# A change to a kernel

A Trainium2 kernel in raw Bass. Each change is traced through the code before it is run; then its result is given, and at the end why.

## The inputs

From the reference program:

~~~python
D_MODEL = 1024
BATCH = 1
SEQ = 256
DEPTH = 2
D_FF = 2816
DN_HEADS = 4
DN_HEAD_DIM = 128
DN_KEY_DIM = DN_HEADS * DN_HEAD_DIM
DN_VAL_DIM = DN_HEADS * DN_HEAD_DIM
DN_CONV = 4
DN_CHUNK = 64
CV_CHANNELS = 512
CV_KERNEL = 31
MLA_HEADS = 4
MLA_Q_LORA = 384
MLA_KV_LORA = 256
MLA_NOPE = 128
MLA_ROPE = 64
MLA_V = 128
ATTN_BLOCK = 128
ROPE_THETA = 10000.0
N_BRANCHES = 3
DEEPNORM_ALPHA = (2 * DEPTH) ** 0.25
DEEPNORM_BETA = (8 * DEPTH) ** -0.25
NORM_EPS = 1e-5
IN_SIZES = (DN_KEY_DIM, DN_KEY_DIM, DN_VAL_DIM, DN_VAL_DIM, DN_HEADS, DN_HEADS,
            2 * CV_CHANNELS, MLA_Q_LORA, MLA_KV_LORA, MLA_ROPE, N_BRANCHES * D_MODEL)
D_IN = sum(IN_SIZES)
N_MIXERS = 2
CONV_WIDTH = 3
ATTN_GROUPS = ((128, 1), (512, 4), (2048, 16))
N_GROUPS = len(ATTN_GROUPS)
HEADS_PER_GROUP = 5
HEAD_DIM = 64
ATTN_WIDTH = N_GROUPS * HEADS_PER_GROUP * HEAD_DIM
N_EXPERTS = 8
TOP_K = 2
D_FF_EXPERT = 2816
RMS_EPS = 1e-6
N_EVEN = (DEPTH + 1) // 2
N_ODD = DEPTH // 2
def setup_inputs(seed=0):
    out = dict(first_inputs(seed))
    for name, value in second_inputs(seed + 1).items():
        if name != "x":
            out[name + "_2"] = value
    return out
def setup_inputs(seed=0):
    import zlib
    import numpy as np
    out = dict(_drawn_inputs(seed))
    spreads = {}
    factors = {'b_gate': 8.0,
     'dn_a_log': 2.888,
     'dn_norm_w': 18.223,
     'cv_glu_b': 7.794,
     'cv_dw_b': 6.033,
     'cv_ln_g': 8.0,
     'cv_ln_b': 8.0,
     'cv_b_pw2': 4.579,
     'mla_q_norm_w': 8.0,
     'mla_kv_norm_w': 8.0}
    for name, (base, spread) in spreads.items():
        noise = np.random.default_rng([zlib.crc32(name.encode()), seed]).standard_normal(out[name].shape)
        drawn = base * np.exp(spread * noise) if base else spread * noise
        out[name] = jnp.asarray(drawn.astype(out[name].dtype))
    for name, factor in factors.items():
        out[name] = (out[name] * factor).astype(out[name].dtype)
    return out
~~~

## The kernel

This version passes the check below. Parts that the changes do not touch are left out, as marked.

~~~python
from contextlib import ExitStack
import numpy as np
import concourse.bass as bass
from concourse import mybir
F32 = mybir.dt.float32
F32R = mybir.dt.float32r
I32 = mybir.dt.int32
ALU = mybir.AluOpType
ACT = mybir.ActivationFunctionType
AX = mybir.AxisListType
P = 128
SEQ, D, DEPTH = 256, 1024, 2
TT = SEQ // P
KD = D // P
FF, FSTEP = 2816, 256
NS = FF // FSTEP
FB = FSTEP // P
HEADS, HD, CHUNK = 4, 128, 64
CV, TAPS = 512, 31
CB = CV // P
QL, KVL, NOPE, ROPE, VD = 384, 256, 128, 64, 128
HALF = ROPE // 2
QB, KVB = QL // P, KVL // P
ALPHA = (2 * DEPTH) ** 0.25
LN_EPS, RMS_EPS, L2_EPS = 1e-5, 1e-6, 1e-6
MLA_SCALE = (NOPE + ROPE) ** -0.5
DN_SCALE = HD ** -0.5
MASKED = -1e30
C_Z, C_GLU, C_CQ, C_KR, C_GATE = 1536, 2056, 3080, 3720, 3784
PANEL = 512
GATE_PANELS = 3 * D // PANEL
AH, AD, AG, AJ = 15, 64, 3, 5
AW = AH * AD
A_SCALE = AD ** -0.5
DILATIONS = (1, 4, 16)
NE = 8
ITEMS = 16
MOD_UNITS = 12
MOD_COLS = 3 * D // MOD_UNITS
FFN_LAYER = 2 * NS
MIX_USES = 20
LN_LAYER = 3
ROW_GATE, ROW_CONV, ROW_GLU, ROW_DWB, ROW_LNG, ROW_LNB, ROW_PW, ROW_QN, ROW_KVN, ROWS = (
    0, 24, 72, 80, 84, 88, 92, 100, 103, 105)
TWO_PI = 2 * np.pi
ROUND = 1.5 * 2.0 ** 23
PI_A = 6.28125
PI_B = float((np.array(TWO_PI - PI_A, np.float32).view(np.int32) & np.int32(-4096)).view(np.float32))
PI_C = float(np.float32(TWO_PI - PI_A - PI_B))
PI_SAFE = 3.1415925
MIXER_PANELS = (
# ... lines 52 to 63 left out
SECOND_PANELS = (
# ... lines 65 to 71 left out
PANEL_WORDS = max(sum(-(-rows // P) * cols for _, rows, cols in [(m, r, c) for m, _, r, _, c in pieces])
                  for _, pieces in MIXER_PANELS + SECOND_PANELS)
def landed(use):
    return 16 * sum(len(MIXER_PANELS[u][1]) for u in range(use % 2, use + 1, 2))
LANDED_LAYER = [landed(MIX_USES - 2), landed(MIX_USES - 1)]
def landed_second(use):
    return DEPTH * LANDED_LAYER[use % 2] + 16 * sum(len(SECOND_PANELS[u][1]) for u in range(use % 2, use + 1, 2))
def build(nc, a, out):
    with ExitStack() as ctx:
        def sb(name, shape, dt=F32):
            return ctx.enter_context(nc.sbuf_tensor(name, shape, dt))
        def sem(name):
            return ctx.enter_context(nc.semaphore(name))
        def v3(tile, at, *dims):
            n = int(np.prod(dims))
            piece = tile[:, at:at + n]
            if len(dims) == 1:
                return piece
            names = "abcd"[:len(dims)]
            return piece.rearrange(f"p ({' '.join(names)}) -> p {' '.join(names)}", **dict(zip(names, dims)))
# ... lines 92 to 97 left out
        H = sb("H", [P, TT, D])
        HT = sb("HT", [P, KD, SEQ])
        ffn_tmp = sb("ffn_tmp", [P, 2 * FB * SEQ])
        row_g = sb("row_g", [P, D])
        row_b = sb("row_b", [P, D])
# ... lines 103 to 116 left out
        mod_col = sb("mod_col", [P, 2 * DEPTH * 24])
        mod_bias = sb("mod_bias", [P, P])
# ... lines 119 to 123 left out
        moments = sb("moments", [P, TT, 2])
        spread = sb("spread", [P, TT, 2])
# ... lines 126 to 129 left out
        banks = ctx.enter_context(nc.psum_tensor("banks", [P, 8, 512], F32))
# ... lines 131 to 134 left out
        def parts(at, step, *dims):
            return [v3(ffn_arena, at + j * step, *dims) for j in range(2)]
        gate_parts, up_parts, down_parts = parts(6144, 2048, KD, FSTEP), parts(10240, 2048, KD, FSTEP), parts(14336, 2048, FB, D)
        x_parts, unit_parts = parts(2048, 2048, KD, SEQ), parts(0, 512, FB, SEQ)
# ... lines 139 to 240 left out
        setup_in, setup_row = sem("setup_in"), sem("setup_row")
# ... lines 242 to 247 left out
        x_high, x_low = sem("x_high"), sem("x_low")
        unit_ready, unit_turned, unit_high = sem("unit_ready"), sem("unit_turned"), sem("unit_high")
        silu_done, act_ready, mod_used = sem("silu_done"), sem("act_ready"), sem("mod_used")
        mod_summed, mod_col_done = sem("mod_summed"), sem("mod_col_done")
        panel_in = [sem("panel0_in"), sem("panel1_in")]
        panel_used = sem("panel_used")
        norm_in, param_in = sem("norm_in"), sem("param_in")
        var_ready, std_ready, norm_done = sem("var_ready"), sem("std_ready"), sem("norm_done")
        turned, ht_ready = sem("turned"), sem("ht_ready")
# ... lines 257 to 296 left out
        def _(sp):
            def row(ap):
                return ap.to_broadcast([P, ap.shape[-1]])
            def columns(s):
                return slice(s * FSTEP, (s + 1) * FSTEP) if isinstance(s, int) else bass.ds(s * FSTEP, FSTEP)
            def gate_load(gate, n, s):
                sp.wait_ge(gate_low, n + s + 1)
                sp.dma_start(gate_w[:], gate[:, :, columns(s % NS if isinstance(s, int) else s)]).then_inc(gate_in, 16)
            def up_load(up, n, s):
                sp.wait_ge(up_low, n + s + 1)
                sp.dma_start(up_w[:], up[:, :, columns(s % NS if isinstance(s, int) else s)]).then_inc(up_in, 16)
            def down_load(down, n, s):
                sp.wait_ge(down_low, n + s + 1)
                blocks = slice(s * FB, (s + 1) * FB) if isinstance(s, int) else bass.ds(s * FB, FB)
                sp.dma_start(down_w[:], down[:, blocks, :]).then_inc(down_in, 16)
            def ffn_loads(gate, up, down, n, mod=None, extra=None):
                def mod_load(s):
                    if mod is not None:
                        source, m = mod
                        sp.wait_ge(mod_used, m * MOD_UNITS + s + 1)
                        sp.dma_start(mod_w, source[:, :, columns(s)]).then_inc(mod_in, 16)
# ... lines 318 to 333 left out
            def by_k(ap):
                return ap.rearrange("(k p) n -> p k n", p=P)
            def of_layer(name, l):
                w = a[name][bass.ds(l, 1)]
                return w.rearrange("o (k p) n -> p (o k) n", p=P)
# ... lines 339 to 352 left out
            def norm_loads(which, l):
                sp.dma_start(row_g[:], row(a[which + "_g"][bass.ds(l, 1), :])).then_inc(norm_in, 16)
                sp.dma_start(row_b[:], row(a[which + "_b"][bass.ds(l, 1), :])).then_inc(norm_in, 16)
            def param_loads(l):
                def to(at, n, name, pat, **kw):
                    sp.dma_start(rows[at:at + n, 0, :], a[name][bass.ds(l, 1)].rearrange(pat, **kw)).then_inc(param_in, 16)
                to(ROW_GATE, 24, "b_gate", "o (b p) -> (o b) p", p=P)
                to(ROW_CONV, 48, "dn_conv_w", "o j (b p) -> (o j b) p", p=P)
# ... lines 361 to 367 left out
                sp.dma_start(rows[0:TAPS * CB, 1, :],
                             a["cv_dw_w"][bass.ds(l, 1)].rearrange("o j (b p) -> (o j b) p", p=P)).then_inc(param_in, 16)
                sp.dma_start(norm_row[:], row(a["dn_norm_w"][bass.ds(l, 1), :])).then_inc(param_in, 16)
                sp.dma_start(head_rows[:, 0:HEADS], row(a["dn_a_log"][bass.ds(l, 1), :])).then_inc(param_in, 16)
                sp.dma_start(head_rows[:, HEADS:], row(a["dn_dt_bias"][bass.ds(l, 1), :])).then_inc(param_in, 16)
            sp.dma_start(H[:], a["x"][0].rearrange("(t p) d -> p t d", p=P)).then_inc(setup_in, 16)
            sp.dma_start(rows[0:96, 0, :], a["mod_b_2"].rearrange("i j (b p) -> (i j b) p", p=P)).then_inc(setup_row, 16)
            sp.dma_start(rows[96:128, 0, :], a["norm_g_2"].rearrange("i j (b p) -> (i j b) p", p=P)).then_inc(setup_row, 16)
# ... lines 376 to 384 left out
                def first_extra():
                    param_loads(l)
                    norm_loads("ln1", l)
# ... lines 388 to 401 left out
            def expert(i):
                e = sp.value_load(plan[0:1, i:i + 1] if isinstance(i, int) else plan[0:1, bass.ds(i, 1)], min_val=0, max_val=NE - 1)
                return [a[name][0, bass.ds(e, 1)].rearrange("o (k p) n -> p (o k) n", p=P)
                        for name in ("moe_w_gate_2", "moe_w_up_2", "moe_w_down_2")]
# ... lines 406 to 417 left out
                    up_load(up, n, s)
                    down_load(down, n, s - 1)
                gate, up, _ = expert(i + 1)
                gate_load(gate, n, NS)
                up_load(up, n, NS)
                down_load(down, n, NS - 1)
            sp.wait_ge(norm_done, DEPTH * LN_LAYER * TT)
            sp.dma_start(row_b[:], row(a["final_g_2"].rearrange("(o d) -> o d", o=1))).then_inc(norm_in, 16)
            for t in range(TT):
                sp.wait_ge(out_ready, t + 1)
                sp.dma_start(out[0, t * P:(t + 1) * P, :], H[:, t, :]).then_inc(stored, 16)
            sp.wait_ge(stored, 16 * TT)
        @block.gpsimd
        def _(pool):
            def keep(tile, op, pattern, base, step, fill):
                pool.drain()
                nc.gpsimd.affine_select(out=tile, in_=tile, pattern=pattern, compare_op=op, fill=fill, base=base,
                                        channel_multiplier=step)
            for tile, value in ((ident, 0.0), (ones, 1.0), (causal, 0.0), (prefix, 1.0), (strict, 1.0), (same, 1.0),
                                (in_chunk, 0.0), (level, 1.0)):
                nc.gpsimd.memset(tile[:], value)
            nc.gpsimd.memset(glu_pad[:, :, 0:32], 0.0)
            for j in range(HALF):
                nc.gpsimd.memset(small[:, 160 + j:161 + j], float(np.float32(10000.0) ** np.float32(-j / HALF)))
            keep(ident[:], ALU.not_equal, [[-1, P]], 0, 1, 1.0)
            keep(causal[:], ALU.is_ge, [[-1, P]], 0, 1, MASKED)
            keep(prefix[:], ALU.is_ge, [[1, P]], 0, -1, 0.0)
            keep(strict[:], ALU.is_ge, [[-1, P]], -1, 1, 0.0)
            for i in range(6):
                b = 1 << i
                m = P // (2 * b)
                tile = level[:, i, :].rearrange("p (m s r) -> p m s r", s=2, r=b)
                keep(tile, ALU.is_ge, [[-2 * b, m], [0, 2], [0, b]], -b, 1, 0.0)
                keep(tile, ALU.is_ge, [[2 * b, m], [0, 2], [0, b]], 2 * b - 1, -1, 0.0)
            pool.drain()
            nc.gpsimd.memset(prefix[0:CHUNK, CHUNK:], 0.0)
            pool.drain()
            nc.gpsimd.memset(strict[CHUNK:, 0:CHUNK], 0.0)
            pool.drain()
            nc.gpsimd.memset(same[0:CHUNK, CHUNK:], 0.0)
            pool.drain()
            nc.gpsimd.memset(same[CHUNK:, 0:CHUNK], 0.0)
            for half in range(2):
                pool.drain()
                nc.gpsimd.memset(in_chunk[half * CHUNK:(half + 1) * CHUNK, half, :], 1.0)
            pool.drain()
            for i in range(6):
                b = 1 << i
                nc.gpsimd.memset(level[:, i, :].rearrange("p (m s r) -> p m s r", s=2, r=b)[:, :, 1, :], 0.0)
            pool.drain().then_inc(const_ready, 1)
            pool.wait_ge(angle_ready, 1)
            nc.gpsimd.memset(band[:, 0, :, :], 0.0)
            keep(band[:, 0, 1, :], ALU.is_ge, [[1, P]], 0, -1, MASKED)
            for g in range(AG):
                for i in (0, 2):
                    keep(band[:, g, i, :], ALU.is_ge, [[-1, P]], 0, 1, MASKED)
            pool.drain().then_inc(setup_done, 1)
            with pool.Fori(0, DEPTH) as l:
                pool.wait_ge(z_taken, l + 1)
                z = z_tok.rearrange("p t (h v) -> p (t h) v", h=HEADS)
                nc.gpsimd.tensor_tensor(z, z, norm_row[:].rearrange("p (o v) -> p o v", o=1).to_broadcast([P, TT * HEADS, HD]),
                                        ALU.mult).then_inc(z_scaled, 1)
                pool.wait_ge(lower_ready, l + 1)
                for i in range(1, 6):
                    if i > 1:
                        pool.wait_ge(turn_done, l * 10 + 2 * (i - 1))
                    nc.gpsimd.tensor_tensor(part.rearrange("p t h c -> p (t h) c"), lower.rearrange("p t h c -> p (t h) c"),
                                            level[:, i:i + 1, :].to_broadcast([P, TT * HEADS, P]), ALU.mult).then_inc(part_ready, 1)
        EXPERTS_AT = DEPTH * FFN_LAYER + NS
        mm = nc.tensor.matmul
        def turn(out, tile):
            k = tile.shape[0]
            return nc.tensor.transpose(out, tile, ident[0:k, 0:k])
        def split_mm(out, w, x, start, stop):
            mm(out, w[0], x[0], start=start, stop=False)
            mm(out, w[0], x[1], start=False, stop=False)
            return mm(out, w[1], x[0], start=False, stop=stop)
        def ffn_in(bank, weights):
            for f in range(FB):
                for k in range(KD):
                    last = split_mm(banks[:, bank, f * SEQ:(f + 1) * SEQ], [w[:, k, f * P:(f + 1) * P] for w in weights],
                                    [v[:, k, :] for v in x_parts], k == 0, k == KD - 1)
            return last
        def slots_in(bank, weights):
            for k in range(KD):
                last = split_mm(banks[:, bank, 0:FSTEP], [v[:, k, :] for v in slot_x_parts], [w[:, k, :] for w in weights], k == 0, k == KD - 1)
            return last
        def ffn_gate(pe, n, s, ffn_in=ffn_in):
            pe.wait_ge(gate_low, n + s + 2)
            pe.wait_ge(silu_done, n + s + 1)
            ffn_in(4, gate_parts).then_inc(gate_done, 1)
        def ffn_up(pe, n, s, ffn_in=ffn_in):
            pe.wait_ge(up_low, n + s + 2)
            pe.wait_ge(unit_ready, n + s + 1)
            ffn_in(5, up_parts).then_inc(up_done, 1)
        def ffn_down(pe, n, s, first=False, final=False, units=unit_parts, width=SEQ):
            pe.wait_ge(down_low, n + s + 2)
            pe.wait_ge(act_ready, n + s + 1)
            for f in range(FB):
                for t in range(width // P):
                    for c in range(2):
                        last = split_mm(banks[:, 2 * t + c, :], [u[:, f, t * P:(t + 1) * P] for u in units],
                                        [w[:, f, c * 512:(c + 1) * 512] for w in down_parts],
                                        first and f == 0, final and f == FB - 1)
            last.then_inc(down_done, 1)
        def ffn_pe(pe, n, f):
            pe.wait_ge(x_low, f * 2 + 2)
            ffn_gate(pe, n, 0)
            ffn_up(pe, n, 0)
            ffn_gate(pe, n, 1)
            ffn_up(pe, n, 1)
            ffn_down(pe, n, 0, first=True)
            with pe.Fori(2, NS) as s:
                ffn_gate(pe, n, s)
                ffn_up(pe, n, s)
                ffn_down(pe, n, s - 1)
            ffn_down(pe, n, NS - 1, final=True)
        def gather_pe(pe, i):
            pe.wait_ge(pick_ready, i + 1)
            for b in range(KD):
                for t in range(TT):
                    last = mm(banks[:, 6 + b // 4, (b % 4) * P:(b % 4 + 1) * P], x_norm[:, t, b * P:(b + 1) * P], pick[:, t, :],
                              start=t == 0, stop=t == TT - 1)
            last.then_inc(gathered, 1)
        def expert_pe(pe, n, i):
            to = dict(units=slot_unit_parts, width=P)
            def turn_units(s):
                pe.wait_ge(unit_ready, n + s + 2)
                for f in range(FB):
                    last = turn(banks[:, 3, f * P:(f + 1) * P], act_t[:, 0, f * P:(f + 1) * P])
                last.then_inc(unit_turned, 1)
            pe.wait_ge(x_low, (i + FFNS) * 2 + 2)
            ffn_gate(pe, n, 0, slots_in)
            ffn_up(pe, n, 0, slots_in)
# ... lines 552 to 574 left out
                last.then_inc(scattered, 1)
        def mod_pe(pe, m):
            pe.wait_ge(mod_summed, m + 1)
            for b in range(24):
                last = mm(banks[:, 4, b:b + 1], mod_sum[:, b * P:(b + 1) * P], ones[:, 0:1], start=True, stop=True)
            last.then_inc(mod_col_done, 1)
        def turn_h(pe, done=None):
            for t in range(TT):
                if done is not None:
                    pe.wait_ge(norm_done, done + t + 1)
                for half in range(2):
                    for j in range(4):
                        b = 4 * half + j
                        last = turn(banks[:, (6, 4)[t] + half, j * P:(j + 1) * P], H[:, t, b * P:(b + 1) * P])
                    last.then_inc(turned, 1)
        act_fn = nc.scalar.activation
        def panel_high(act, n, s, landed_, done, tile, weights, high):
            act.wait_ge(landed_, (n + s) * 16 + 16)
            act.wait_ge(done, n + s + 1)
            for half in halves(tile):
                act_fn(weights[0][:, half, :], tile[:, half, :], ACT.Copy).then_inc(high, 1)
        def halves(tile):
            k = tile.shape[1] // 2
            return slice(0, k), slice(k, 2 * k)
        def gate_act(act, n, s):
            panel_high(act, n, s, gate_in, gate_done, gate_w, gate_parts, gate_high)
        def up_act(act, n, s):
            panel_high(act, n, s, up_in, up_done, up_w, up_parts, up_high)
        def down_act(act, n, s):
            panel_high(act, n, s, down_in, down_done, down_w, down_parts, down_high)
        def x_high_act(act, x=x_parts, width=SEQ):
            act.drain()
            for half in halves(HT):
                act_fn(x[0][:, half, :], HT[:, half, 0:width], ACT.Copy).then_inc(x_high, 1)
        def silu_act(act, n, s, width):
            act.wait_ge(gate_done, n + s + 2)
            act.wait_ge(unit_ready, n + s + 1)
            act_fn(ffn_tmp[:, 0:width], banks[:, 4, 0:width], ACT.Silu).then_inc(silu_done, 1)
        def ffn_act(act, n):
            def step(s, final=False):
                silu_act(act, n, s, FB * SEQ)
                if not final:
                    gate_act(act, n, s + 1)
                    up_act(act, n, s + 1)
                down_act(act, n, s)
                act.wait_ge(unit_ready, n + s + 2)
                act_fn(unit_parts[0], act_t, ACT.Copy).then_inc(unit_high, 1)
            gate_act(act, n, 0)
            up_act(act, n, 0)
            with act.Fori(0, NS - 1) as s:
                step(s)
            step(NS - 1, True)
        def expert_act(act, n, weigh_act):
            def unit_act(s):
                act.wait_ge(unit_turned, n + s - EXPERTS_AT + 1)
                act_fn(slot_unit_parts[0], banks[:, 3, 0:FSTEP].rearrange("p (f c) -> p f c", f=FB), ACT.Copy).then_inc(unit_high, 1)
            def step(s):
                silu_act(act, n, s, FSTEP)
                if not isinstance(s, int):
                    unit_act(s - 1)
                gate_act(act, n, s + 1)
                up_act(act, n, s + 1)
                down_act(act, n, s)
# ... lines 638 to 642 left out
        def std_act(act, m, eps):
            act.wait_ge(var_ready, m)
            act_fn(spread[:, :, 0], moments[:, :, 1], ACT.Sqrt, bias=eps).then_inc(std_ready, 1)
        def ht_act(act, before):
            for i in range(4):
                t, half = i // 2, i % 2
                act.wait_ge(turned, before + i + 1)
                act_fn(HT[:, 4 * half:4 * half + 4, t * P:(t + 1) * P],
                       banks[:, (6, 4)[t] + half, :].rearrange("p (b c) -> p b c", b=4), ACT.Copy).then_inc(ht_ready, 1)
        tt, ts, stt = nc.vector.tensor_tensor, nc.vector.tensor_scalar, nc.vector.scalar_tensor_tensor
        def wide(ap, *dims):
            if len(dims) == 2:
                return ap.rearrange("p (a o) -> p a o", o=1).to_broadcast([P, *dims])
            return ap.rearrange("p (a b o) -> p a b o", b=dims[1], o=1).to_broadcast([P, *dims])
        def mod_vec(dve, m, j, cols):
            dve.wait_ge(mod_in, (m * MOD_UNITS + j) * 16 + 16)
            ts(mod_sum[:, cols], mod_w[:, 0, :], misc_col[:, 0:1], None, ALU.mult)
            for k in range(1, KD):
                dve.drain()
                stt(mod_sum[:, cols], mod_w[:, k, :], misc_col[:, k:k + 1], mod_sum[:, cols], ALU.mult, ALU.add)
            dve.drain().then_inc(mod_used, 1)
        def panel_low(dve, n, s, high, tile, weights, low):
            for i, half in enumerate(halves(tile)):
                dve.wait_ge(high, (n + s) * 2 + i + 1)
                last = tt(weights[1][:, half, :], tile[:, half, :], weights[0][:, half, :].bitcast(F32), ALU.subtract)
            last.then_inc(low, 1)
        def gate_vec(dve, n, s):
            panel_low(dve, n, s, gate_high, gate_w, gate_parts, gate_low)
        def up_vec(dve, n, s):
            panel_low(dve, n, s, up_high, up_w, up_parts, up_low)
        def down_vec(dve, n, s):
            panel_low(dve, n, s, down_high, down_w, down_parts, down_low)
        def x_low_vec(dve, f, x=x_parts, width=SEQ):
            for i, half in enumerate(halves(HT)):
                dve.wait_ge(x_high, f * 2 + i + 1)
                tt(x[1][:, half, :], HT[:, half, 0:width], x[0][:, half, :].bitcast(F32), ALU.subtract).then_inc(x_low, 1)
        def unit_vec(dve, n, s, width):
            dve.wait_ge(silu_done, n + s + 2)
            dve.wait_ge(up_done, n + s + 2)
            tt(v3(ffn_tmp, FB * SEQ, width), ffn_tmp[:, 0:width], banks[:, 5, 0:width], ALU.mult).then_inc(unit_ready, 1)
        def ffn_vec(dve, n, m=None):
            def step(s, final=False):
                if not final:
                    gate_vec(dve, n, s + 1)
                if m is not None:
                    mod_vec(dve, m, s, slice(s * MOD_COLS, (s + 1) * MOD_COLS) if isinstance(s, int) else bass.ds(s * MOD_COLS, MOD_COLS))
                dve.drain()
                unit_vec(dve, n, s, FB * SEQ)
                if not final:
                    up_vec(dve, n, s + 1)
                down_vec(dve, n, s)
                dve.wait_ge(unit_high, n + s + 1)
                tt(unit_parts[1], act_t, unit_parts[0].bitcast(F32), ALU.subtract).then_inc(act_ready, 1)
            gate_vec(dve, n, 0)
            up_vec(dve, n, 0)
            with dve.Fori(0, NS - 1) as s:
                step(s)
            step(NS - 1, True)
            if m is not None:
                mod_vec(dve, m, NS, slice(NS * MOD_COLS, 3 * D))
                dve.drain().then_inc(mod_summed, 1)
        def expert_vec(dve, n):
            def low_units(s):
                dve.wait_ge(unit_high, n + s + 1)
                tt(slot_unit_parts[1], banks[:, 3, 0:FSTEP].rearrange("p (f c) -> p f c", f=FB), slot_unit_parts[0].bitcast(F32),
                   ALU.subtract).then_inc(act_ready, 1)
            def step(s):
                if not isinstance(s, int):
                    low_units(s - 1)
                gate_vec(dve, n, s + 1)
                unit_vec(dve, n, s, FSTEP)
                up_vec(dve, n, s + 1)
                down_vec(dve, n, s)
            step(0)
            with dve.Fori(1, NS) as s:
                step(s)
            low_units(NS - 1)
        def layer_norm(dve, m, scale, mod=None):
            for t in range(TT):
                stt(H[:, t, :], H[:, t, :], scale, acc[:, t, :], ALU.mult, ALU.add)
            if mod is not None:
                dve.wait_ge(mod_col_done, mod + 1)
                tt(mod_col[:, bass.ds(mod * 24, 24)], banks[:, 4, 0:24], mod_bias[:, bass.ds(mod * 24, 24)], ALU.add)
            dve.drain()
            for t in range(TT):
                for half in range(2):
                    nc.vector.bn_stats(stats[:, t, half, :], H[:, t, half * 512:(half + 1) * 512])
            dve.drain()
            for t in range(TT):
                nc.vector.bn_aggr(moments[:, t, :], stats[:, t, :, :])
            dve.drain().then_inc(var_ready, 1)
            dve.wait_ge(std_ready, m)
            nc.vector.reciprocal(spread[:, :, 1], spread[:, :, 0])
            dve.drain()
            dve.wait_ge(norm_in, m * 32)
            for t in range(TT):
                ts(H[:, t, :], H[:, t, :], moments[:, t, 0:1], spread[:, t, 1:2], ALU.subtract, ALU.mult)
                dve.drain()
                tt(H[:, t, :], H[:, t, :], row_g[:], ALU.mult)
                dve.drain()
                tt(H[:, t, :], H[:, t, :], row_b[:], ALU.add).then_inc(norm_done, 1)
        def mixer_pe(pe, l):
            def panel_ready(use):
                pe.wait_ge(panel_in[use % 2], l * LANDED_LAYER[use % 2] + landed(use))
                return panel[use % 2]
            def pair_bank(i):
                if i >= 4:
                    pe.wait_ge(pair_taken, l * 23 + i - 3)
                return banks[:, 4 + i % 4, :]
            def project(tile, c, bank, half):
                for k in range(KD):
                    last = mm(bank[:, half * SEQ:(half + 1) * SEQ], tile[:, k, c:c + P], HT[:, k, :], start=k == 0, stop=k == KD - 1)
                return last
            def projection(use, first_pair):
                tile = v3(panel_ready(use), 0, KD, PANEL)
                for j in range(2):
                    bank = pair_bank(first_pair + j)
                    for half in range(2):
                        last = project(tile, (2 * j + half) * P, bank, half)
                    last.then_inc(pair_done, 1)
                    if j == 1:
                        pe.drain().then_inc(panel_used, 1)
            pe.wait_ge(param_in, l * 208 + 208)
            pe.wait_ge(ht_ready, l * 12 + 8)
            turn(banks[:, 7, 0:ROWS], rows[0:ROWS, 0, :])
            turn(banks[:, 7, P:P + TAPS * CB], rows[0:TAPS * CB, 1, :]).then_inc(param_turned, 1)
            for use in range(3):
                projection(use, 2 * use)
                if use == 0:
                    pe.wait_ge(param_ready, l + 1)
# ... lines 773 to 891 left out
            def out_pairs(tile, src, kb, j, y, need, count):
                pe.wait_ge(need, count)
                for half in range(2):
                    b = 2 * j + half
                    for k in range(kb):
                        last = mm(banks[:, 4 + j, half * SEQ:(half + 1) * SEQ], tile[:, k, b * P:(b + 1) * P], src[:, k, :],
                                  start=k == 0, stop=k == kb - 1)
                last.then_inc(y_done, 1)
# ... lines 900 to 1019 left out
            def copy(out, src):
                return act_fn(out, src, ACT.Copy)
            def flat(ap):
                return ap.rearrange("p a b -> p (a b)")
            def gate_pair(i):
                act.wait_ge(pair_done, l * 22 + i)
                for half in range(2):
                    b = 2 * (i - 11) + half
                    last = act_fn(gates[:, b, :], banks[:, 4 + i % 4, half * SEQ:(half + 1) * SEQ], ACT.Sigmoid,
                                  bias=pcol[:, ROW_GATE + b:ROW_GATE + b + 1])
                last.then_inc(pair_taken, 1)
# ... lines 1031 to 1169 left out
        def mixer_vec(dve, l):
            def one(ap):
                return ap.rearrange("p (o c) -> p o c", o=1)
            def th(ap):
                return ap.rearrange("p (t h) -> p t h", t=TT)
# ... lines 1175 to 1263 left out
            dve.drain()
            tt(inv8, one(ident[:]).to_broadcast([P, TT * HEADS, P]), inv8, ALU.subtract).then_inc(inv_start, 1)
            for t in range(TT):
                nc.vector.bn_stats(lora_stats[:, t, 0, :], lora[:, t, 0:QL])
# ... lines 1268 to 1277 left out
            for i in range(5):
                for t in range(TT):
# ... lines 1280 to 1283 left out
                    f = inv_t[:, t, :, :].rearrange("p h c -> p (h c)")
                    tt(f, f, banks[:, t, :], ALU.subtract).then_inc(step_done, 1)
                if i < 4:
                    dve.drain()
# ... lines 1288 to 1306 left out
            for c in range(4):
                t, r = c // 2, slice((c % 2) * CHUNK, (c % 2 + 1) * CHUNK)
                if c:
                    dve.wait_ge(read_done, l * 3 + c)
                    tt(v_new[r, t, :, :].rearrange("p h c -> p (h c)"), u_tok[r, t, :, :].rearrange("p h c -> p (h c)"),
                       banks[r, 0, :], ALU.subtract).then_inc(v_new_ready, 1)
                if c < 3:
                    dve.wait_ge(write_done, l * 3 + c + 1)
# ... lines 1315 to 1341 left out
            def merge(j, first_y, first_gate):
                dve.wait_ge(y_done, l * 12 + first_y + j + 1)
                tt(branch, banks[:, 4 + j, :].rearrange("p (a b) -> p a b", a=2), gates[:, first_gate + 2 * j:first_gate + 2 * j + 2, :], ALU.mult)
                dve.drain()
                m = merged[:, 2 * j:2 * j + 2, :]
                tt(m, m, branch, ALU.add).then_inc(y_merged, 1)
                dve.drain()
# ... lines 1349 to 1390 left out
        NORMS = DEPTH * LN_LAYER
        FFN2 = DEPTH * FFN_LAYER
        FFNS = 2 * DEPTH + 1
        PAIRS, TAKEN = DEPTH * 22, DEPTH * 23
        @block.tensor
        def _(pe):
            for s in (gate_done, up_done, down_done):
                pe.drain().then_inc(s, 1)
            pe.drain().then_inc(panel_used, 2)
            pe.wait_ge(const_ready, 1)
            pe.wait_ge(setup_in, 16)
            turn_h(pe)
            pe.wait_ge(setup_row, 112)
            pe.wait_ge(pos_ready, 1)
            turn(banks[:, 0, 0:P], rows[:, 0, :])
            turn(banks[:, 0, P:P + 32], rows[0:32, 1, :])
            turn(banks[:, 0, 160:164], small[0:2 * TT, 192:192 + P]).then_inc(setup_turned, 1)
            pe.wait_ge(col_ready, 1)
            with pe.Fori(0, DEPTH) as l:
                n = l * FFN_LAYER
                ffn_pe(pe, n, l * 2)
                mod_pe(pe, l * 2)
                turn_h(pe, l * 6)
                mixer_pe(pe, l)
                turn_h(pe, l * 6 + 2)
                ffn_pe(pe, n + NS, l * 2 + 1)
                mod_pe(pe, l * 2 + 1)
                turn_h(pe, l * 6 + 4)
            def norm_pe(j):
                pe.wait_ge(norm_done, 2 * (NORMS + 1 + j))
                for q in range(4):
                    for half in range(2):
                        b = 2 * q + half
                        for t in range(TT):
                            last = turn(banks[:, 4 + q, half * SEQ + t * P:half * SEQ + (t + 1) * P], x_norm[:, t, b * P:(b + 1) * P])
                    last.then_inc(turned, 1)
                pe.wait_ge(diag_ready, j + 1)
                for i in range(2):
                    last = mm(banks[:, i, :], ones[:], diag[:, 4 * i:4 * i + 4, :].rearrange("p b c -> p (b c)"), start=True, stop=True)
                last.then_inc(grow_done, 1)
                pe.wait_ge(ht_ready, 4 * (NORMS + 2 + j))
                pe.wait_ge(grow_ready, j + 1)
            def panel_ready(use):
                pe.wait_ge(panel_in[use % 2], landed_second(use))
                return panel[use % 2]
            norm_pe(0)
            for use in range(6):
# ... lines 1438 to 1542 left out
            gather_pe(pe, 0)
            with pe.Fori(0, items) as i:
                expert_pe(pe, EXPERTS_AT + i * NS, i)
        @block.scalar
        def _(act):
            act.drain().then_inc(silu_done, 1)
            ht_act(act, 0)
            act.wait_ge(setup_turned, 1)
            act_fn(mod_bias[:], banks[:, 0, 0:P], ACT.Copy)
            act_fn(misc_col[:, 0:8], banks[:, 0, P:P + 8], ACT.Silu)
            act_fn(misc_col[:, 8:32], banks[:, 0, P + 8:P + 32], ACT.Copy)
            act_fn(small[:, 320:324], banks[:, 0, 160:164], ACT.Copy).then_inc(col_ready, 1)
            act.wait_ge(angle_ready, 1)
            act_fn(sine.rearrange("p s t c -> p (s t c)"), arena[:, 0:P], ACT.Sin)
            act_fn(cosine.rearrange("p s t c -> p (s t c)"), arena[:, P:2 * P], ACT.Sin).then_inc(rope_ready, 1)
            with act.Fori(0, DEPTH) as l:
                n = l * FFN_LAYER
                x_high_act(act)
                ffn_act(act, n)
                std_act(act, l * LN_LAYER + 1, 4 * LN_EPS)
                ht_act(act, l * 12 + 4)
                mixer_act(act, l)
                std_act(act, l * LN_LAYER + 2, LN_EPS)
                ht_act(act, l * 12 + 8)
                x_high_act(act)
                ffn_act(act, n + NS)
                std_act(act, l * LN_LAYER + 3, 4 * LN_EPS)
                ht_act(act, l * 12 + 12)
            def rms_act(j):
                act.wait_ge(var_ready, NORMS + 1 + j)
                for t in range(TT):
                    act_fn(x_norm[:, t, :], H[:, t, :], ACT.Square, accum_out=moments[:, t, 1:2])
                act.drain()
                act_fn(spread[:, :, 0], moments[:, :, 1], ACT.Sqrt, scale=1.0 / D, bias=RMS_EPS).then_inc(std_ready, 1)
            def norm_act(j):
                rms_act(j)
                for q in range(4):
                    act.wait_ge(turned, 4 * (NORMS + 1 + j) + q + 1)
                    for half in range(2):
                        b = 2 * q + half
                        last = act_fn(HT[:, b, :], banks[:, 4 + q, half * SEQ:(half + 1) * SEQ], ACT.Identity,
                                      scale=mod_scale[:, b:b + 1], bias=mod_col[:, 24 * j + b:24 * j + b + 1])
                    last.then_inc(ht_ready, 1)
                act.wait_ge(grow_done, j + 1)
                for i in range(2):
                    last = act_fn(gate_row[:, i * 512:(i + 1) * 512], banks[:, i, :], ACT.Copy)
                last.then_inc(grow_ready, 1)
            norm_act(0)
            for i in range(8):
                act.wait_ge(pair_done, PAIRS + i + 1)
                dst = b_conv if i < 4 else c_conv
                act_fn(dst[:, 2 * (i % 4):2 * (i % 4) + 2, :], banks[:, 4 + i % 4, :].rearrange("p (a b) -> p a b", a=2), ACT.Copy).then_inc(pair_taken, 1)
            norm_act(1)
            x_high_act(act)
            ffn_act(act, FFN2)
            norm_act(2)
            for i in range(12):
# ... lines 1600 to 1602 left out
                dst = a_qk[:, t, use * PANEL:use * PANEL + cols] if i < 8 else a_v[:, t, (use - 4) * cols:(use - 3) * cols]
                act_fn(dst, banks[:, 4 + i % 4, 0:cols], ACT.Copy).then_inc(pair_taken, 1)
            def blocks_act(dst, bank, q):
                if q < 3:
                    return act_fn(dst[:, 2 * q:2 * q + 2, :], banks[:, bank, :].rearrange("p (a b) -> p a b", a=2), ACT.Copy)
                act_fn(dst[:, 6, :], banks[:, bank, 0:SEQ], ACT.Copy)
                return act_fn(dst[0:AW % P, 7, :], banks[0:AW % P, bank, SEQ:], ACT.Copy)
# ... lines 1610 to 1626 left out
            def gathered_act(i):
                act.wait_ge(gathered, i + 1)
                for b in range(KD):
                    last = act_fn(HT[:, b, 0:P], banks[:, 6 + b // 4, (b % 4) * P:(b % 4 + 1) * P], ACT.Identity,
                                  scale=mod_scale[:, b:b + 1], bias=mod_col[:, 72 + b:73 + b])
                last.then_inc(x_ready, 1)
                x_high_act(act, slot_x_parts, P)
# ... lines 1634 to 1638 left out
            with act.Fori(0, items) as i:
                def weigh_act():
                    act.wait_ge(weigh_turned, i + 1)
                    act_fn(weighT.rearrange("p t c -> p (t c)"), banks[:, 2, 0:SEQ], ACT.Copy).then_inc(weigh_taken, 1)
                n = EXPERTS_AT + i * NS
                expert_act(act, n, weigh_act)
                gathered_act(i + 1)
                act.wait_ge(down_done, n + NS + 1)
                for c in range(2):
                    last = act_fn(slot_out[:, c * 512:(c + 1) * 512], banks[:, c, :], ACT.Copy)
                last.then_inc(slots_taken, 1)
            rms_act(4)
        @block.vector
        def _(dve):
            for s in (gate_low, up_low, down_low, unit_ready, mod_used):
                dve.drain().then_inc(s, 1)
            dve.wait_ge(setup_row, 112)
            nc.vector.tensor_copy(small[0:2 * TT, 192:192 + P], small[0:2 * TT, 0:P].bitcast(I32)).then_inc(pos_ready, 1)
            dve.wait_ge(const_ready, 1)
            dve.wait_ge(col_ready, 1)
            angle, other, turns = arena[:, 0:P], arena[:, P:2 * P], arena[:, 2 * P:3 * P]
            for i in range(2 * TT):
                ts(angle[:, i * HALF:(i + 1) * HALF], inv_freq, small[:, 320 + i:321 + i], None, ALU.mult)
# ... lines 1662 to 1685 left out
                nc.vector.tensor_copy(band[:, g, :, :].rearrange("p i (m r) -> p (i m) r", r=r),
                                      hot.rearrange("p (o r) -> p o r", o=1).to_broadcast([P, 3 * P // r, r]))
            dve.drain().then_inc(angle_ready, 1)
            dve.wait_ge(rope_ready, 1)
            with dve.Fori(0, DEPTH) as l:
                n = l * FFN_LAYER
                x_low_vec(dve, l * 2)
                ffn_vec(dve, n, l * 2)
                dve.wait_ge(down_done, n + NS + 1)
                layer_norm(dve, l * LN_LAYER + 1, 2 * ALPHA, l * 2)
                mixer_vec(dve, l)
                layer_norm(dve, l * LN_LAYER + 2, ALPHA)
                x_low_vec(dve, l * 2 + 1)
                ffn_vec(dve, n + NS, l * 2 + 1)
                dve.wait_ge(down_done, n + 2 * NS + 1)
                layer_norm(dve, l * LN_LAYER + 3, 2 * ALPHA, l * 2 + 1)
            def norm_vec(j):
                m = NORMS + 1 + j
                dve.drain()
                stt(mod_scale, mod_col[:, 24 * j + 8:24 * j + 16], 1.0, mod_bias[:, 96 + 8 * j:104 + 8 * j], ALU.add, ALU.mult)
                dve.drain().then_inc(var_ready, 1)
                for b in range(KD):
# ... lines 1708 to 1712 left out
                for t in range(TT):
                    ts(x_norm[:, t, :], H[:, t, :], spread[:, t, 1:2], None, ALU.mult).then_inc(norm_done, 1)
            def residual(j, src):
                dve.wait_ge(grow_ready, j + 1)
                for t in range(TT):
                    tt(x_norm[:, t, :], src[:, t, :], gate_row[:], ALU.mult)
                dve.drain()
                for t in range(TT):
                    tt(H[:, t, :], H[:, t, :], x_norm[:, t, :], ALU.add)
# ... lines 1722 to 1736 left out
            tt(conv_o, conv_o, b_conv, ALU.mult).then_inc(conv_ready, 1)
            dve.wait_ge(mix_done, DEPTH + 1)
            residual(0, acc)
            norm_vec(1)
# ... lines 1741 to 1799 left out
            last.then_inc(a_o_ready, 1)
            dve.wait_ge(mix_done, DEPTH + 2)
            residual(2, acc)
            norm_vec(3)
# ... lines 1804 to 1810 left out
            def first_largest(src, top, hot):
                nc.vector.tensor_reduce(top, src, AX.X, ALU.max)
                dve.drain()
                tt(r_eq, src, wide(top, TT, NE), ALU.is_equal)
                dve.drain()
                tt(r_eq, r_eq, rank, ALU.mult)
                dve.drain()
                nc.vector.tensor_reduce(r_top, r_eq, AX.X, ALU.max)
                dve.drain()
                tt(hot, r_eq, wide(r_top, TT, NE), ALU.is_equal)
                dve.drain()
# ... lines 1822 to 1824 left out
            first_largest(r_rest, r_second, r_hot2)
            tt(r_exp, r_second, r_first, ALU.subtract).then_inc(route_exp, 1)
            nc.vector.memset(prefix[0:CHUNK, CHUNK:], 1.0)
            tt(chosen, r_hot1, r_hot2, ALU.add)
# ... lines 1829 to 1857 left out
            def by_item(ap):
                return ap.rearrange("p (i o) -> p i o", o=1).to_broadcast([P, ITEMS, NE])
            def by_expert(ap):
                return ap.rearrange("p (o e) -> p o e", o=1).to_broadcast([P, ITEMS, NE])
            def pick_expert(out_, src):
                tt(item_tmp, item_hot, by_expert(src), ALU.mult)
                dve.drain()
                nc.vector.tensor_reduce(out_, item_tmp, AX.X, ALU.add)
                dve.drain()
# ... lines 1867 to 1885 left out
            def pick_vec(i):
                for t in range(TT):
                    last = ts(pick[:, t, :], count_up, mod_sum[:, bass.ds(256 + t * ITEMS + i, 1)], None, ALU.is_equal)
                last.then_inc(pick_ready, 1)
# ... lines 1890 to 1909 left out
            dve.drain().then_inc(var_ready, 1)
            dve.wait_ge(std_ready, NORMS + 5)
            nc.vector.reciprocal(spread[:, :, 1], spread[:, :, 0])
            dve.wait_ge(norm_in, NORMS * 32 + 16)
            dve.drain()
            for t in range(TT):
                stt(H[:, t, :], H[:, t, :], spread[:, t, 1:2], row_b[:], ALU.mult, ALU.mult).then_inc(out_ready, 1)
_INS = ['x', 'positions', 'ln1_g', 'ln1_b', 'ffn1_w_gate', 'ffn1_w_up', 'ffn1_w_down', 'w_in', 'b_gate', 'dn_conv_w',
        'dn_a_log', 'dn_dt_bias', 'dn_norm_w', 'dn_w_o', 'cv_glu_b', 'cv_dw_w', 'cv_dw_b', 'cv_ln_g', 'cv_ln_b',
# ... lines 1919 to 1922 left out
def kernel(**inputs):
# ... lines 1924 to 1929 left out
    for name in _INS:
        v = _np.ascontiguousarray(inputs[name])
        arrays[f"in_{name}_dram"] = v
        args[name] = nc.dram_tensor(f"in_{name}_dram", v.shape, _mybir.dt.from_np(v.dtype), kind="ExternalInput").ap()
    out = nc.dram_tensor("out_0_dram", (1, SEQ, D), F32, kind="ExternalOutput").ap()
# ... lines 1935 to 1938 left out
~~~

## The check

Each version is built for the chip and then run in the instruction-level simulator with its race detector on. The run must end, and the outputs must be finite and agree with the reference within bounds. A version can fail by a data race, a semaphore race, a deadlock, NaN or inf, wrong values, a read of memory that it has not written, or a refusal by the build. The simulator fills memory that was never written with NaN and refuses most reads of bytes that still belong to an earlier tile.

## Change 1, to the kernel above

~~~diff
--- before.py
+++ after.py
@@ -421,7 +421,7 @@
                 gate_load(gate, n, NS)
                 up_load(up, n, NS)
                 down_load(down, n, NS - 1)
-            sp.wait_ge(norm_done, DEPTH * LN_LAYER * TT)
+            sp.wait_ge(norm_done, (DEPTH * LN_LAYER + 1) * TT)
             sp.dma_start(row_b[:], row(a["final_g_2"].rearrange("(o d) -> o d", o=1))).then_inc(norm_in, 16)
             for t in range(TT):
                 sp.wait_ge(out_ready, t + 1)
@@ -578,10 +578,9 @@
             for b in range(24):
                 last = mm(banks[:, 4, b:b + 1], mod_sum[:, b * P:(b + 1) * P], ones[:, 0:1], start=True, stop=True)
             last.then_inc(mod_col_done, 1)
-        def turn_h(pe, done=None):
-            for t in range(TT):
-                if done is not None:
-                    pe.wait_ge(norm_done, done + t + 1)
+        def turn_h(pe, done):
+            for t in range(TT):
+                pe.wait_ge(norm_done, done + t + 1)
                 for half in range(2):
                     for j in range(4):
                         b = 4 * half + j
@@ -602,6 +601,13 @@
             panel_high(act, n, s, up_in, up_done, up_w, up_parts, up_high)
         def down_act(act, n, s):
             panel_high(act, n, s, down_in, down_done, down_w, down_parts, down_high)
+        def turned_tile(t):
+            bank = (6, 4)[t]
+            return banks[:, bank:bank + 2, :].rearrange("p h (j c) -> p (h j) c", j=4)
+        def turned_act(act, before):
+            for t in range(TT):
+                act.wait_ge(turned, before + 2 * t + 2)
+                act_fn(x_parts[0][:, :, t * P:(t + 1) * P], turned_tile(t), ACT.Copy).then_inc(x_high, 1)
         def x_high_act(act, x=x_parts, width=SEQ):
             act.drain()
             for half in halves(HT):
@@ -676,6 +682,11 @@
             for i, half in enumerate(halves(HT)):
                 dve.wait_ge(x_high, f * 2 + i + 1)
                 tt(x[1][:, half, :], HT[:, half, 0:width], x[0][:, half, :].bitcast(F32), ALU.subtract).then_inc(x_low, 1)
+        def turned_vec(dve, f):
+            for t in range(TT):
+                c = slice(t * P, (t + 1) * P)
+                dve.wait_ge(x_high, f * 2 + t + 1)
+                tt(x_parts[1][:, :, c], turned_tile(t), x_parts[0][:, :, c].bitcast(F32), ALU.subtract).then_inc(x_low, 1)
         def unit_vec(dve, n, s, width):
             dve.wait_ge(silu_done, n + s + 2)
             dve.wait_ge(up_done, n + s + 2)
@@ -720,9 +731,6 @@
         def layer_norm(dve, m, scale, mod=None):
             for t in range(TT):
                 stt(H[:, t, :], H[:, t, :], scale, acc[:, t, :], ALU.mult, ALU.add)
-            if mod is not None:
-                dve.wait_ge(mod_col_done, mod + 1)
-                tt(mod_col[:, bass.ds(mod * 24, 24)], banks[:, 4, 0:24], mod_bias[:, bass.ds(mod * 24, 24)], ALU.add)
             dve.drain()
             for t in range(TT):
                 for half in range(2):
@@ -731,16 +739,17 @@
             for t in range(TT):
                 nc.vector.bn_aggr(moments[:, t, :], stats[:, t, :, :])
             dve.drain().then_inc(var_ready, 1)
+            dve.wait_ge(norm_in, m * 32)
+            for t in range(TT):
+                stt(H[:, t, :], H[:, t, :], moments[:, t, 0:1], row_g[:], ALU.subtract, ALU.mult)
             dve.wait_ge(std_ready, m)
             nc.vector.reciprocal(spread[:, :, 1], spread[:, :, 0])
             dve.drain()
-            dve.wait_ge(norm_in, m * 32)
-            for t in range(TT):
-                ts(H[:, t, :], H[:, t, :], moments[:, t, 0:1], spread[:, t, 1:2], ALU.subtract, ALU.mult)
-                dve.drain()
-                tt(H[:, t, :], H[:, t, :], row_g[:], ALU.mult)
-                dve.drain()
-                tt(H[:, t, :], H[:, t, :], row_b[:], ALU.add).then_inc(norm_done, 1)
+            for t in range(TT):
+                stt(H[:, t, :], H[:, t, :], spread[:, t, 1:2], row_b[:], ALU.mult, ALU.add).then_inc(norm_done, 1)
+                if t == 0 and mod is not None:
+                    dve.wait_ge(mod_col_done, mod + 1)
+                    tt(mod_col[:, bass.ds(mod * 24, 24)], banks[:, 4, 0:24], mod_bias[:, bass.ds(mod * 24, 24)], ALU.add)
         def mixer_pe(pe, l):
             def panel_ready(use):
                 pe.wait_ge(panel_in[use % 2], l * LANDED_LAYER[use % 2] + landed(use))
@@ -763,7 +772,7 @@
                     if j == 1:
                         pe.drain().then_inc(panel_used, 1)
             pe.wait_ge(param_in, l * 208 + 208)
-            pe.wait_ge(ht_ready, l * 12 + 8)
+            pe.wait_ge(ht_ready, l * 4 + 4)
             turn(banks[:, 7, 0:ROWS], rows[0:ROWS, 0, :])
             turn(banks[:, 7, P:P + TAPS * CB], rows[0:TAPS * CB, 1, :]).then_inc(param_turned, 1)
             for use in range(3):
@@ -1398,8 +1407,6 @@
                 pe.drain().then_inc(s, 1)
             pe.drain().then_inc(panel_used, 2)
             pe.wait_ge(const_ready, 1)
-            pe.wait_ge(setup_in, 16)
-            turn_h(pe)
             pe.wait_ge(setup_row, 112)
             pe.wait_ge(pos_ready, 1)
             turn(banks[:, 0, 0:P], rows[:, 0, :])
@@ -1408,16 +1415,16 @@
             pe.wait_ge(col_ready, 1)
             with pe.Fori(0, DEPTH) as l:
                 n = l * FFN_LAYER
+                turn_h(pe, l * 6)
                 ffn_pe(pe, n, l * 2)
                 mod_pe(pe, l * 2)
-                turn_h(pe, l * 6)
+                turn_h(pe, l * 6 + 2)
                 mixer_pe(pe, l)
-                turn_h(pe, l * 6 + 2)
+                turn_h(pe, l * 6 + 4)
                 ffn_pe(pe, n + NS, l * 2 + 1)
                 mod_pe(pe, l * 2 + 1)
-                turn_h(pe, l * 6 + 4)
             def norm_pe(j):
-                pe.wait_ge(norm_done, 2 * (NORMS + 1 + j))
+                pe.wait_ge(norm_done, 2 * (NORMS + 2 + j))
                 for q in range(4):
                     for half in range(2):
                         b = 2 * q + half
@@ -1428,7 +1435,7 @@
                 for i in range(2):
                     last = mm(banks[:, i, :], ones[:], diag[:, 4 * i:4 * i + 4, :].rearrange("p b c -> p (b c)"), start=True, stop=True)
                 last.then_inc(grow_done, 1)
-                pe.wait_ge(ht_ready, 4 * (NORMS + 2 + j))
+                pe.wait_ge(ht_ready, 4 * (DEPTH + 1 + j))
                 pe.wait_ge(grow_ready, j + 1)
             def panel_ready(use):
                 pe.wait_ge(panel_in[use % 2], landed_second(use))
@@ -1546,7 +1553,6 @@
         @block.scalar
         def _(act):
             act.drain().then_inc(silu_done, 1)
-            ht_act(act, 0)
             act.wait_ge(setup_turned, 1)
             act_fn(mod_bias[:], banks[:, 0, 0:P], ACT.Copy)
             act_fn(misc_col[:, 0:8], banks[:, 0, P:P + 8], ACT.Silu)
@@ -1557,17 +1563,15 @@
             act_fn(cosine.rearrange("p s t c -> p (s t c)"), arena[:, P:2 * P], ACT.Sin).then_inc(rope_ready, 1)
             with act.Fori(0, DEPTH) as l:
                 n = l * FFN_LAYER
-                x_high_act(act)
+                turned_act(act, l * 12)
                 ffn_act(act, n)
                 std_act(act, l * LN_LAYER + 1, 4 * LN_EPS)
                 ht_act(act, l * 12 + 4)
                 mixer_act(act, l)
                 std_act(act, l * LN_LAYER + 2, LN_EPS)
-                ht_act(act, l * 12 + 8)
-                x_high_act(act)
+                turned_act(act, l * 12 + 8)
                 ffn_act(act, n + NS)
                 std_act(act, l * LN_LAYER + 3, 4 * LN_EPS)
-                ht_act(act, l * 12 + 12)
             def rms_act(j):
                 act.wait_ge(var_ready, NORMS + 1 + j)
                 for t in range(TT):
@@ -1577,7 +1581,7 @@
             def norm_act(j):
                 rms_act(j)
                 for q in range(4):
-                    act.wait_ge(turned, 4 * (NORMS + 1 + j) + q + 1)
+                    act.wait_ge(turned, 4 * (NORMS + j) + q + 1)
                     for half in range(2):
                         b = 2 * q + half
                         last = act_fn(HT[:, b, :], banks[:, 4 + q, half * SEQ:(half + 1) * SEQ], ACT.Identity,
@@ -1652,6 +1656,8 @@
         def _(dve):
             for s in (gate_low, up_low, down_low, unit_ready, mod_used):
                 dve.drain().then_inc(s, 1)
+            dve.wait_ge(setup_in, 16)
+            dve.drain().then_inc(norm_done, TT)
             dve.wait_ge(setup_row, 112)
             nc.vector.tensor_copy(small[0:2 * TT, 192:192 + P], small[0:2 * TT, 0:P].bitcast(I32)).then_inc(pos_ready, 1)
             dve.wait_ge(const_ready, 1)
@@ -1689,13 +1695,13 @@
             dve.wait_ge(rope_ready, 1)
             with dve.Fori(0, DEPTH) as l:
                 n = l * FFN_LAYER
-                x_low_vec(dve, l * 2)
+                turned_vec(dve, l * 2)
                 ffn_vec(dve, n, l * 2)
                 dve.wait_ge(down_done, n + NS + 1)
                 layer_norm(dve, l * LN_LAYER + 1, 2 * ALPHA, l * 2)
                 mixer_vec(dve, l)
                 layer_norm(dve, l * LN_LAYER + 2, ALPHA)
-                x_low_vec(dve, l * 2 + 1)
+                turned_vec(dve, l * 2 + 1)
                 ffn_vec(dve, n + NS, l * 2 + 1)
                 dve.wait_ge(down_done, n + 2 * NS + 1)
                 layer_norm(dve, l * LN_LAYER + 3, 2 * ALPHA, l * 2 + 1)
~~~

### Trace

1. The diff, hunk by hunk.
- SP: the final `norm_done` wait goes from 12 to 14.
- `turn_h`: `done` becomes mandatory.
- New `turned_tile`, `turned_act`: ACT reads PSUM banks 6,7 (t=0) and 4,5 (t=1), writes `x_parts[0]`, increments `x_high`.
- New `turned_vec`: DVE reads the same banks and `x_parts[0]`, writes `x_parts[1]`, increments `x_low`.
- `layer_norm`: the `mod_col` add moves, and the arithmetic is regrouped over `H`, `moments`, `row_g`, `spread`, `row_b`.
- `mixer_pe`: the `ht_ready` wait becomes `l * 4 + 4`.
- PE main: the setup turn goes, the loop's turns move, and `norm_pe` has new counts for `norm_done` and `ht_ready`.
- ACT main: three `ht_act` calls go, `turned_act` replaces two `x_high_act`, and the `norm_act` count of `turned` drops.
- DVE main: a `setup_in` wait plus `norm_done` += 2, and `turned_vec` twice per layer.

2. `norm_done` count. DVE starts it with `dve.drain().then_inc(norm_done, TT)`, so 2. Each layer adds 6. At l=0 `turn_h(pe, 0)` waits 1 and 2 (the seed), `turn_h(pe, 2)` waits 3 and 4 (after ln1), and `turn_h(pe, 4)` waits 5 and 6 (after ln2). ln3 brings 8. At l=1 the first turn waits 7 and 8, so it sees ln3 of layer 0; the others wait 9 to 12. After the loop the count is 14, which is SP's `(6 + 1) * 2`. Norm 0 brings 16, which is `2 * (6 + 2 + 0)`. All agree.

3. `turned` and `ht_ready`. Each `turn_h` adds 4 to `turned`, three times a layer. At l=0 `turned_act(act, 0)` waits 2 and 4, `ht_act(act, 4)` waits 5 to 8, `turned_act(act, 8)` waits 10 and 12. At l=1 they begin from 12, 16 and 20. After two layers the count is 24, and `norm_act(0)` waits `4 * (6 + 0) + q + 1`, from 25 to 28. `ht_ready` now grows by 4 per layer: `mixer_pe` waits 4, then 8. After norm j it is 8 + 4(j+1), equal to `4 * (DEPTH + 1 + j)`. These agree.

4. `x_high` and `x_low`. Two increments each per FFN, as before. `ffn_pe` waits `f * 2 + 2` with f = 0..3 in the layers. The retained `x_high_act` for FFN2 also gives two, so later bases stand.

5. Shape and layout of `turned_tile`. `banks[:, 6:8, :]` has steps 512 and 1, split as h, j, c with steps 512, 128, 1. Since 4 × 128 = 512, h and j merge into 8 blocks of step 128. PE wrote block `b = 4 * half + j` in bank `+ half` at `j*P`, so merged index equals b. The destination `x_parts[0][:, :, t*P:(t+1)*P]` is [128, 8, 128], which matches. The read spans two banks; the Trainium skill's advanced-details page states that trn2 may read multiple PSUM banks with a single instruction. The DVE subtract has one PSUM input and one SBUF input, within the one-PSUM-input rule. Both outputs are SBUF.

6. Do ACT, DVE and PE meet in a bank? For t=0, ACT reads 6,7 after `turned` +2, when PE has moved to 4,5. DVE reads 6,7 after `x_high` +1, when ACT has finished its t=0 read and goes to 4,5. For t=1, DVE reads 4,5 after ACT's second increment. PE's next write to bank 4 is `ffn_gate`, behind `pe.wait_ge(x_low, f * 2 + 2)`, hence after both DVE reads. ACT's next PSUM read is `silu_act`, behind `gate_done`. Every pair is ordered.

7. Does the moved `mod_col` add leave bank 4 exposed? DVE reads `banks[:, 4, 0:24]` after the t=0 `norm_done` and before the t=1 `stt`. The earlier increment releases only PE's t=0 turn, in banks 6,7. The write to bank 4 waits the second increment, carried by an instruction that follows the add on DVE's strict FIFO. After ln3 of the last layer, `norm_pe(0)` writes bank 4 only at 16, later still. `mod_pe` stands before `turn_h` on PE and waits only `mod_summed`, so `dve.wait_ge(mod_col_done, mod + 1)` cannot close a cycle. The next `mod_vec` writing `mod_sum` still follows that wait in DVE order. `norm_vec` drains before it reads `mod_col`.

8. Arithmetic of `layer_norm`. First (H − mean)·g, then ·rstd + b, which is the old expression regrouped. `moments` is drained before `var_ready`. The first `stt` pair writes H; reciprocal and `dve.drain()` precede the second pair, which reads H and `spread`. The `norm_in` wait now precedes `std_ready`, but ACT's `std_act` needs only `var_ready`, already given. ACT's concurrent access to `moments` is a read. No missing drain appears.

9. First use of H. PE lost `pe.wait_ge(setup_in, 16)`. DVE now waits it before the increment by 2, and PE waits `norm_done` 1 before transposing H. `const_ready`, which covers `ident`, remains ahead. The setup turns use bank 0, read by ACT before `col_ready`. DVE reaches the increment without waiting for PE, so startup cannot lock.

10. Reuse of `x_parts`. ACT writes the t=0 half once the first tile is normed. The previous FFN's PE reads ended before `down_done`, which DVE awaited before the norm; mixer work on DVE precedes ln2. At l=0 ACT reaches this write after its `angle_ready` wait and the two Sin calls, as it did before. `x_high_act` began with `act.drain()`; `turned_act` has none, but its source is PSUM written by PE and covered by `turned`, so no ACT result is read back.

11. Removed `ht_act` at startup, before the second FFN and at loop end. HT is now filled only for the mixer, whose PE reads wait the new `ht_ready`. `norm_act` refills HT before `x_high_act` for FFN2. The next `ht_act` write follows PE's `turned`, issued after the mixer's HT reads. Without the trailing `ht_act`, ACT goes to `rms_act`, where `var_ready` is 7 only after DVE's drain past ln3, so H is settled and the old `moments` is no longer needed.

12. Do loads overwrite `row_g` and `row_b` early? The norm loads sit partly in lines left out (388 to 401 and `ffn_loads`), so any `norm_done` count there cannot be checked. The printed SP count, 14, puts the `row_b` reload after the last `stt` of ln3.

13. Forecast: the counts, bank handoffs and drains all close. The riskiest new access is DVE's read of banks 4,5 in `turned_vec` against PE's next gate matmul, closed by `pe.wait_ge(x_low, f * 2 + 2)`. The offset of `norm_done` against unprinted SP lines is the remaining doubt. A pass is expected.

Verdict before the run: it passes the check (chance of passing: 83 in 100).

### Result

The version passed the check.

## Why change 1 passed

A near version read memory that it had not written, or went out of bounds:

~~~text
RuntimeError: Attempt to read data for sbuf tensor ffn_arena_49 (id: 43) accessed memory that's potentially conflicting with
  - arena (line 82, 
~~~

From that version to this one (the hunks that bear on the fault; 4 others are left out):

~~~diff
--- before.py
+++ after.py
@@ -1409,6 +1408,4 @@
             pe.drain().then_inc(panel_used, 2)
             pe.wait_ge(const_ready, 1)
-            pe.wait_ge(setup_in, 16)
-            turn_h(pe)
             pe.wait_ge(setup_row, 112)
             pe.wait_ge(pos_ready, 1)
@@ -1419,14 +1416,14 @@
             with pe.Fori(0, DEPTH) as l:
                 n = l * FFN_LAYER
+                turn_h(pe, l * 6)
                 ffn_pe(pe, n, l * 2)
                 mod_pe(pe, l * 2)
-                turn_h(pe, l * 6)
+                turn_h(pe, l * 6 + 2)
                 mixer_pe(pe, l)
-                turn_h(pe, l * 6 + 2)
+                turn_h(pe, l * 6 + 4)
                 ffn_pe(pe, n + NS, l * 2 + 1)
                 mod_pe(pe, l * 2 + 1)
-                turn_h(pe, l * 6 + 4)
             def norm_pe(j):
-                pe.wait_ge(norm_done, 2 * (NORMS + 1 + j))
+                pe.wait_ge(norm_done, 2 * (NORMS + 2 + j))
                 for q in range(4):
                     for half in range(2):
@@ -1557,5 +1554,4 @@
         def _(act):
             act.drain().then_inc(silu_done, 1)
-            turned_act(act, 0)
             act.wait_ge(setup_turned, 1)
             act_fn(mod_bias[:], banks[:, 0, 0:P], ACT.Copy)
@@ -1568,4 +1564,5 @@
             with act.Fori(0, DEPTH) as l:
                 n = l * FFN_LAYER
+                turned_act(act, l * 12)
                 ffn_act(act, n)
                 std_act(act, l * LN_LAYER + 1, 4 * LN_EPS)
@@ -1661,4 +1657,6 @@
             for s in (gate_low, up_low, down_low, unit_ready, mod_used):
                 dve.drain().then_inc(s, 1)
+            dve.wait_ge(setup_in, 16)
+            dve.drain().then_inc(norm_done, TT)
             dve.wait_ge(setup_row, 112)
             nc.vector.tensor_copy(small[0:2 * TT, 192:192 + P], small[0:2 * TT, 0:P].bitcast(I32)).then_inc(pos_ready, 1)
~~~

The place that could most easily break is the count of `x_high`, which tells DVE when to read `x_parts[0]`. `x_parts[0]` is a view of `ffn_arena`, and by the message `ffn_arena` may share bytes with `arena`, where startup builds the angles that the two Sin calls read. The allocation lines are left out.

The near version called `turned_act(act, 0)` before `act.wait_ge(setup_turned, 1)`. ACT filled `x_parts[0]`, then DVE and ACT used other columns of `arena` for startup, and only then did the loop read the operand as `ffn_arena`. The refused read is likely `x_low_vec` for FFN2, not one at l=0, since `x_parts` starts at column 2048 and the angles take columns below 384; the message does not name the instruction.

The passing version has `turned_act(act, l * 12)` inside the loop. At l=0 ACT reaches it after `act.wait_ge(angle_ready, 1)` and both Sin calls. DVE gives `angle_ready` after a drain, and its own loop follows `dve.wait_ge(rope_ready, 1)`. So the last startup use of the `arena` ranges shown precedes the first write of `x_parts[0]`.

PE turns H in the loop too, so the banks hold the tile when ACT copies it, and `norm_done` is seeded with 2 in place of the removed `setup_in` wait. The counts then close: 14 for the final SP load, 16 for `norm_pe(0)`, 24 `turned` before `norm_act(0)`. The deciding rule, that the simulator refuses most reads of bytes another tensor has since taken, comes from the message and the check's text.

On a chip. No chip run of this version is shown, and a pass in the simulator leaves that open.

The trace in hindsight. The forecast was right. Step 4 decided it: `x_high` grows by two per FFN, so it is 8 after the layers, and the waits for 9 and 10 in `x_low_vec` for FFN2 are met only by the retained `x_high_act`. It gave the right counts without saying that `arena` may share bytes with `ffn_arena`; step 13 instead ranked the handoff of banks 4 and 5 as riskiest.

Recounted: `norm_done` 2, 8, 14, then 16 after norm 0; `turned` 12 per layer, then 25 to 28; `ht_ready` 4 per layer.

Step 12 left open any `norm_done` wait in unprinted SP lines, which the seed of 2 would release early. The pass settles that only for this simulator run.

To carry over. When a first fill of an operand is moved across startup code in a kernel whose buffers may alias, check that the last startup use of the shared bytes comes before that fill, and recount every semaphore the move seeds or drops.
